# A change to a kernel

A Trainium2 kernel in raw Bass. Each change is traced through the code before it is run; then its result is given, and at the end why.

## The inputs

From the reference program:

~~~python
D_MODEL = 2048
BATCH = 1
SEQ = 256
DEPTH = 1
HEAD_DIM = 128
A_Q_HEADS = 8
A_KV_HEADS = 2
A_GROUP = A_Q_HEADS // A_KV_HEADS
WINDOW = 128
A_BLOCK = 128
B_HEADS = 8
GRID_W = 64
WIN_H = 8
WIN_W = 16
Q_COL_BLOCK = 16
K_COL_SPAN = Q_COL_BLOCK + WIN_W
D_FF = 5632
CONV_W = 3
ROPE_THETA = 10000.0
EPS = 1e-6
NEG = -1e30
A_Q_DIM = A_Q_HEADS * HEAD_DIM
A_KV_DIM = A_KV_HEADS * HEAD_DIM
B_DIM = B_HEADS * HEAD_DIM
IN_SPLITS = [A_Q_DIM, A_KV_DIM, A_KV_DIM, B_DIM, B_DIM, B_DIM, D_MODEL, D_MODEL]
IN_COLS = sum(IN_SPLITS)
NSA_HEADS = 8
NSA_KV_GROUPS = 2
NSA_HG = NSA_HEADS // NSA_KV_GROUPS
NSA_DK = 128
NSA_WIDTH = NSA_HEADS * NSA_DK
KV_W = NSA_KV_GROUPS * NSA_DK
CMP_BLOCK = 32
CMP_STRIDE = 16
SEL_BLOCK = 64
SEL_TOPN = 16
WINDOW_2 = 512
Q_BLOCK = 128
FORCE = 1e4
NEG_2 = -1e30
RET_HEADS = 4
RET_DK = 256
RET_DV = 256
RET_WIDTH = RET_HEADS * RET_DV
RET_CHUNK = 128
ROPE_BASE = 10000.0
GN_EPS = 1e-6
MIX_WIDTH = NSA_WIDTH + RET_WIDTH
T5_BUCKETS = 32
def setup_inputs(seed=0):
    out = dict(first_inputs(seed))
    for name, value in second_inputs(seed + 1).items():
        if name != "x":
            out[name + "_2"] = value
    return out
def setup_inputs(seed=0):
    import zlib
    import numpy as np
    out = dict(_drawn_inputs(seed))
    spreads = {}
    factors = {'norm_mix': 7.425,
     'a_q_norm': 8.0,
     'a_k_norm': 8.0,
     'a_sink': 8.0,
     'b_q_norm': 8.0,
     'b_k_norm': 8.0,
     'b_rpb': 3.307,
     'conv_b': 40.488,
     'cmp_pe_k_2': 64.0,
     'cmp_b1_k_2': 200.0,
     'cmp_b1_v_2': 200.0,
     'norm_ffn': 8.0,
     'norm_mix_pre_2': 4.097,
     'cmp_w1_k_2': 4.323,
     'cmp_w2_k_2': 4.268,
     'cmp_pe_v_2': 38.485,
     't5_bias_2': 7.441,
     'norm_mix_post_2': 51.546,
     'norm_mlp_pre_2': 39.886,
     'norm_mlp_post_2': 53.074}
    for name, (base, spread) in spreads.items():
        noise = np.random.default_rng([zlib.crc32(name.encode()), seed]).standard_normal(out[name].shape)
        drawn = base * np.exp(spread * noise) if base else spread * noise
        out[name] = __import__('jax').numpy.asarray(drawn.astype(out[name].dtype))
    for name, factor in factors.items():
        out[name] = (out[name] * factor).astype(out[name].dtype)
    return out
~~~

## The kernel

This version passes the check below. Parts that the changes do not touch are left out, as marked.

~~~python
import math
import numpy as np
import concourse.bass as bass
from concourse import mybir
F32 = mybir.dt.float32
F32R = mybir.dt.float32r
ACT = mybir.ActivationFunctionType
ALU = mybir.AluOpType
AX = mybir.AxisListType
P = 128
SEQ = 256
NT = SEQ // P
D = 2048
KC = D // P
DFF1 = 5632
DFF2 = 8192
EPS = 1e-6
# ... lines 18 to 20 left out
COLS = 512
RAW_SLOTS = 4
SPLIT_SLOTS = 4
AHEAD = 3
# ... lines 25 to 28 left out
RET_BLOCKS = 8
N_GATES = 24
RET_HEADS, RET_D = 4, 256
NCMP, CMP_BLOCK, CMP_STRIDE = 15, 32, 16
UP1_PASSES = [(0, 4), (4, 4), (8, 3)]
UP2_PASSES = 4
# ... lines 35 to 48 left out
S_RET = S_IN2 + 8 * IN2_BLOCKS
S_OUT2 = S_RET + 8 * RET_BLOCKS
S_UP2, S_DOWN2 = [], []
# ... lines 52 to 56 left out
N_STEPS = _s
# ... lines 58 to 63 left out
R_RET = R_IN2 + IN2_BLOCKS
R_OUT2 = R_RET + RET_BLOCKS
R_DOWN2 = [R_OUT2 + 4 + 4 * i for i in range(UP2_PASSES)]
# ... lines 67 to 71 left out
C_UP2 = [22 + 4 * i for i in range(UP2_PASSES)]
T_MERGE, T_FFN1, T_MIX2, T_RETO, T_MLP2 = 0, 8, 16, 24, 28
Q_GAIN = {"mix1": 0, "ffn1": 16, "mix2": 32, "mlp2": 48}
Q_BQ, Q_BK = 64, 65
Q_CONVW = 66
Q_CONVB = Q_CONVW + 3 * 88
Q_B1K = Q_CONVB + 88
Q_B1V = Q_B1K + 1
Q_PEK = Q_B1V + 1
Q_PEV = Q_PEK + CMP_BLOCK
# ... lines 82 to 87 stand in the diff
    def __init__(self, eng, sem):
        self.eng, self.sem, self.n, self.past = eng, sem, 0, 0
# ... lines 90 to 94 left out
    def link(self, ins):
        self.n += 1
        ins.then_inc(self.sem, 1)
        self.eng.wait_ge(self.sem, self.past + self.n)
def shape_constants():
# ... lines 100 to 104 left out
    def tiles(m):
# ... lines 106 to 148 left out
def build(nc, a, out, scratch, scratch_cols, scratch_scales):
# ... lines 150 to 154 left out
    x_rows = at("x_rows", [P, NT, D], 0)
    ot = at("ot", [P, KC, SEQ], 0)
    raw = [at(f"raw{i}", [P, 4, COLS], 16 + 8 * i) for i in range(RAW_SLOTS)]
    wh = [at(f"wh{i}", [P, 2, COLS], 48 + 4 * i, F32R) for i in range(SPLIT_SLOTS)]
    wl = [at(f"wl{i}", [P, 2, COLS], 64 + 4 * i, F32R) for i in range(SPLIT_SLOTS)]
    ha = at("ha", [P, KC, 2, SEQ], 80, F32R)
    hb = at("hb", [P, KC, 2, SEQ], 112, F32R)
# ... lines 162 to 179 left out
    rows = at("rows", [P, NT, D], 148)
# ... lines 181 to 185 left out
    y_rows = rows
    gain_row = at("gain_row", [P, D], 184)
# ... lines 188 to 228 left out
    ident = at("ident", [P, P], small)
    par = at("par", [P, Q_COLS], small + 0.5)
    sums = at("sums", [P, 16], small + 2.5)
    rstd = at("rstd", [P, 16], small + 2.5625)
    neghalf = at("neghalf", [P, 32], small + 2.625)
# ... lines 234 to 245 left out
    squares = at("squares", [P, COLS], 218)
    part = at("part", [P, 6, NT, 4], small + 3.625)
# ... lines 248 to 250 left out
    last_gained = at("last_gained", [P, NT, COLS], 16)
    unused = at("unused", [P, 4], small + 3.5625)
    rsb = at("rsb", [P, 2, 4], small + 3.5)
    psum = nc.alloc_psum_tensor("psum", [P, 8, COLS], F32)
# ... lines 255 to 273 stand in the diff
    bias_in = [nc.alloc_semaphore(f"bias_in{i}") for i in range(2)]
    t5_bias_in = [nc.alloc_semaphore(f"t5_bias_in{i}") for i in range(2)]
# ... lines 276 to 279 left out
    (hi_done, lo_done, mm_done, row_free, chan_free) = (
        sem[n] for n in ("hi_done", "lo_done", "mm_done", "row_free", "chan_free"))
# ... lines 282 to 293 left out
    QK_BANK, SC_BANK, PT_BANK, O_BANK = 4, 5, 6, 7
    def row_bank(g):
        for first in R_DOWN1[:2] + R_DOWN2:
            if first <= g < first + 4:
                return 2 * (g - first)
        return 6 if g == R_OUT1 + 3 else 2 * (g % 2)
    def fill_bank(F):
        return 4 + F % 2 if F in (T_FFN1 + 6, T_FFN1 + 7) else 4 + F % 4
# ... lines 302 to 308 left out
    def _(sp):
# ... lines 310 to 352 left out
        for u in range(4, 12):
            b, j = u // 4, u % 4
            weight_load(u, 0, w_in[:, 4 * j:4 * j + 4, b * COLS:(b + 1) * COLS])
            if b == 1:
                cols = slice(j * COLS, (j + 1) * COLS)
                sp.dma_start(x_rows[:, :, cols], x_view[:, :, cols]).then_inc(x_rows_in[j], 16)
            elif j == 0:
                sp.dma_start(ident[:], a["ident"]).then_inc(sem["ident_in"], 16)
# ... lines 361 to 388 left out
                weight_load(S_BRANCH // 2 + j, i, w[:, 4 * (j % 2):4 * (j % 2) + 4, bass.ds(i * COLS, COLS)])
# ... lines 390 to 397 stand in the diff
            sp.wait_ge(sem["scales_out"], 32 * (use + 1))
            sp.dma_start(rstd_row[:], bass.AP(scratch_scales.tensor, SEQ * use, [[0, P], [1, SEQ]])
                         ).then_inc(sem["rstd_row_ok"], 16)
        wu = view("w_up")
        for (j0, n), su, sd in zip(UP1_PASSES, S_UP1, S_DOWN1):
            peeled = 0
            if j0 == 0:
# ... lines 405 to 411 stand in the diff
                    col = (j // 4) * DFF1 + (j0 + peeled) * COLS
                    u = su // 2 + j
                    sp.wait_ge(lo_done, 2 * (u - RAW_SLOTS) + 2 + 16 * i)
                    sp.dma_start(raw[u % RAW_SLOTS][:], wu[:, 4 * (j % 4):4 * (j % 4) + 4,
                                                           bass.ds(i * COLS + col, COLS)]
# ... lines 417 to 447 left out
                sp.wait_ge(sem["t5_rows_ok"], 1)
                sp.dma_start(scratch, t5_rows[:]).then_inc(sem["t5_st"], 16)
                sp.wait_ge(sem["t5_cols_ok"], 1)
                sp.dma_start(scratch_cols.rearrange("(c p) h -> p c h", p=P), t5_cols[:]).then_inc(sem["t5_st"], 16)
            if u == 12:
                sp.wait_ge(sem["t5_st"], 32)
                sp.dma_start(cmp_dist[:], bass.AP(scratch_cols.tensor, 8, [[8, P], [128, 23], [1, 8]])
                             ).then_inc(sem["cmp_dist_in"], 16)
# ... lines 456 to 460 left out
        def t5_bias(h):
# ... lines 462 to 464 left out
                sp.wait_ge(sem["t5_mm"], 2)
            for t in range(NT):
                src = bass.AP(scratch.tensor, 512 * h + P * t + 1, [[1, P], [1, SEQ]])
# ... lines 468 to 479 left out
        for j in range(4):
            weight_load(S_OUT2 // 2 + j, 0, w_out2[:, 4 * j:4 * j + 4, 0:COLS])
        sp.wait_ge(sem["at_osb"], outs_before(NH))
        sp.dma_start(gain_row[:], bass.AP(a["norm_mix_post_2"].tensor, 0, [[0, P], [1, D]])
                     ).then_inc(sem["grow_in"], 16)
        column_blocks(S_OUT2 + 8, "w_out_2", 0, 4, COLS, 3)
# ... lines 486 to 492 stand in the diff
            if p == UP2_PASSES - 1:
                sp.wait_ge(sem["gained"], 4)
                sp.wait_ge(row_free, FREE + R_OUT2 + 4)
                sp.dma_start(gain_row[:], bass.AP(a["norm_mlp_post_2"].tensor, 0, [[0, P], [1, D]])
# ... lines 497 to 510 stand in the diff
        pool.memset(neghalf[:], -0.5).then_inc(sem["consts_set"], 1)
        for i in range(FREE):
            pool.memset(unused[:, i:i + 1], 0.0).then_inc(row_free, 1)
            pool.memset(unused[:, 2 + i:3 + i], 0.0).then_inc(chan_free, 1)
        pool.wait_ge(sem["consts_set"], 1)
        def inverse_root(dst, src, scale, n, done):
            chain.link(pool.tensor_scalar(dst, src, scale, EPS, ALU.mult, ALU.add))
            pool.tensor_tensor(dst, dst, neghalf[:, 0:n], ALU.pow).then_inc(done, 1)
        def norm(n):
            pool.wait_ge(sem["norm_ss"], 8 * n + 8)
# ... lines 521 to 532 stand in the diff
        pool.wait_ge(sem["near_in"], 16)
        def masked_bias(h):
            pool.wait_ge(bias_in[h % 2], 64 * (h // 2 + 1))
            pool.tensor_tensor(bias[h % 2][:], bias[h % 2][:], near[:], ALU.add).then_inc(sem["bias_ok"], 1)
# ... lines 537 to 544 left out
        for p in range(2):
            pool.memset(u_pad[p][:, :, 0:1], 0.0).then_inc(sem["cmask_in"], 1)
            pool.memset(u_pad[p][:, :, SEQ + 1:SEQ + 2], 0.0).then_inc(sem["cmask_in"], 1)
        norm(2)
# ... lines 549 to 557 stand in the diff
        def ahead(step, i=0, m=0):
            q = step + AHEAD
            if q < 8 and q % 2 == 0:
                act.wait_ge(raw_first[q // 2], 16)
            else:
                act.wait_ge(raw_in[q // 2 % RAW_SLOTS], 16 * (q // 8 + 1) + 16 * m * i)
            if q >= SPLIT_SLOTS:
                act.wait_ge(mm_done, q - SPLIT_SLOTS + 1 + 8 * m * i)
            act.activation(wh[q % SPLIT_SLOTS][:], raw[q // 2 % RAW_SLOTS][:, 2 * (q % 2):2 * (q % 2) + 2, :],
                           ACT.Copy).then_inc(hi_done, 1)
        def row_blocks(step0, g0, n, per, evac, extra=None):
            if per != 8 or extra:
                for b in range(n):
                    for j in range(per):
                        ahead(step0 + per * b + j)
                        if extra:
                            extra(b, j)
                    evac(b, g0 + b, step0 + per * (b + 1), 0, 0)
                return
            if n % 2:
                for j in range(8):
                    ahead(step0 + j)
                evac(0, g0, step0 + 8, 0, 0)
            with act.Fori(0, n // 2) as i:
                for b in (n % 2, n % 2 + 1):
                    for j in range(8):
                        ahead(step0 + 8 * b + j, i, 2)
                    evac(b, g0 + b, step0 + 8 * (b + 1), i, 2)
        def copy_rows(dst, n, b0=0):
            def evac(b, g, end, i, m):
                act.wait_ge(mm_done, end + 8 * m * i)
                for t in range(NT):
                    ins = act.activation(dst[:, b + b0 + m * i, t, :], psum[:, 2 * (g % 2) + t, :], ACT.Copy,
                                         scale=rstd[:, 2 * n + t:2 * n + t + 1])
# ... lines 592 to 598 left out
                    act.wait_ge(sem["norm_ss"], 8 * n + 2 * c + t)
                act.activation(squares[:], src[:, t, c * COLS:(c + 1) * COLS], ACT.Square,
                               accum_out=part[:, n, t, c:c + 1]).then_inc(sem["norm_ss"], 1)
        def fill_hi(dst, fill0, f, gain):
            F = fill0 + f
            act.wait_ge(sem["tr_full"], F + 1)
            for k in (2 * f, 2 * f + 1):
                ins = act.activation(dst[:, k, 0, :], psum[:, fill_bank(F), SEQ * (k % 2):SEQ * (k % 2) + SEQ],
                                     ACT.Copy, scale=par[:, Q_GAIN[gain] + k:Q_GAIN[gain] + k + 1])
            ins.then_inc(sem["tr_hi"], 1)
# ... lines 609 to 670 left out
        act.wait_ge(sem["consts_set"], 1)
        act.activation(squares[:, 0:32], neghalf[:], ACT.Copy).then_inc(sem["act_warm"], 1)
        act.wait_ge(sem["act_warm"], 1)
# ... lines 674 to 691 left out
                act.wait_ge(sem["norm_rs"], 1)
# ... lines 693 to 700 left out
                           ).then_inc(sem["ot_hi"], 1)
# ... lines 702 to 710 left out
        def merged_hi(n):
            for f in range(2):
                F = T_MERGE + 2 * n + f
                act.wait_ge(sem["tr_full"], F + 1)
                act.activation(hb[:, 2 * (F - T_MERGE):2 * (F - T_MERGE) + 2, 0, :],
                               psum[:, 4 + F % 4, :].rearrange("p (a b) -> p a b", a=2), ACT.Copy
                               ).then_inc(sem["tr_hi"], 1)
# ... lines 718 to 730 left out
                    ins.then_inc(sem["sig_done"], 1)
# ... lines 732 to 736 left out
        row_blocks(S_OUT1, R_OUT1, 4, 8, no_evac, extra=out1_hook)
        def up1_stage(p, j, v, pair, i):
            if j == 0:
                act.wait_ge(sem["cmask_in"], 4)
# ... lines 741 to 790 left out
        def pair(bank, n=2 * SEQ, rows=P):
# ... lines 792 to 802 left out
                act.wait_ge(sem["t5_mm"], 2)
                act.activation(t5_cols[:].rearrange("p c h -> p (c h)"), psum[:, 6, 0:32], ACT.Copy
                               ).then_inc(sem["t5_cols_ok"], 1)
# ... lines 806 to 816 left out
                               ).then_inc(sem["hid_copied"], 1)
# ... lines 818 to 824 left out
                act.wait_ge(sem["hid_tr"], 1)
# ... lines 826 to 845 left out
                act.wait_ge(sem["kall_mm"], 1)
                act.wait_ge(sem["t5_st"], 32)
                act.activation(k_all[:, 0:2, :], pair(4), ACT.Copy).then_inc(sem["kall_ok"], 1)
# ... lines 849 to 855 left out
                    act.wait_ge(sem["norm_rs"], 3)
# ... lines 857 to 861 left out
                act.wait_ge(sem["kall_mm"], 2)
                act.activation(k_all[:, 2:4, :], pair(4), ACT.Copy).then_inc(sem["kall_ok"], 1)
# ... lines 864 to 881 left out
                               ).then_inc(sem["ot_hi"], 1)
            if s % 8 == 7:
                copy_rows(ret, 2)(s // 8, R_RET + s // 8, S_RET + s + 1, 0, 0)
        def mix_stage(b, j):
            if b:
                if j == 4:
                    sum_squares(3, rows, b - 1)
                return
            if j == 0:
                act.wait_ge(row_free, FREE + R_RET + RET_BLOCKS)
                act.activation(ret[:, 7, :, :], ret[:, 7, :, :], ACT.Silu).then_inc(sem["silu_g"], 1)
            if j in (1, 4):
                for f in range(2 * (j == 4), 2 * (j == 4) + 2):
                    F = T_RETO + f
# ... lines 896 to 914 stand in the diff
                act.activation(u_sum[:], psum[:, 4 * (c % 2):4 * (c % 2) + 4, 0:SEQ], ACT.Copy
                               ).then_inc(sem["usum_done"], 1)
            if j == 3:
                act.wait_ge(sem["act_ready"], 11 + c + 1 + 4 * i)
                act.activation(ha[:, 4 * (c % 4):4 * (c % 4) + 4, 0, :], u_act[:], ACT.Copy).then_inc(sem["hb_hi"], 1)
# ... lines 920 to 930 stand in the diff
                    if 1 <= b < 5:
                        up2_stage(j, 4 * p + b - 1, i)
# ... lines 933 to 949 stand in the diff
    @block.vector
    def _(dve):
        chain = Chain(dve, sem["dve_chain"])
        def ahead(step, i=0, m=0):
            q = step + AHEAD
            dve.wait_ge(hi_done, q + 1 + 8 * m * i)
            dve.tensor_tensor(wl[q % SPLIT_SLOTS][:], raw[q // 2 % RAW_SLOTS][:, 2 * (q % 2):2 * (q % 2) + 2, :],
                              wh[q % SPLIT_SLOTS][:].bitcast(F32), ALU.subtract).then_inc(lo_done, 1)
        def row_blocks(step0, g0, n, per, evac, extra=None):
            if per != 8 or extra or n == 4:
                for b in range(n):
                    for j in range(per):
                        ahead(step0 + per * b + j)
                        if extra:
                            extra(b, j)
                    evac(b, g0 + b, step0 + per * (b + 1), 0, 0)
                return
            if n % 2:
                for j in range(8):
                    ahead(step0 + j)
                evac(0, g0, step0 + 8, 0, 0)
            with dve.Fori(0, n // 2) as i:
                for b in (n % 2, n % 2 + 1):
                    for j in range(8):
                        ahead(step0 + 8 * b + j, i, 2)
                    evac(b, g0 + b, step0 + 8 * (b + 1), i, 2)
        def no_evac(b, g, end, i, m):
            pass
        def fill_lo(dst, fill0, f, gain):
            F = fill0 + f
            dve.wait_ge(sem["tr_hi"], F + 1)
            for k in (2 * f, 2 * f + 1):
                col = Q_GAIN[gain] + k
                ins = dve.scalar_tensor_tensor(
                    dst[:, k, 1, :], psum[:, fill_bank(F), SEQ * (k % 2):SEQ * (k % 2) + SEQ], par[:, col:col + 1],
                    dst[:, k, 0, :].bitcast(F32), ALU.mult, ALU.subtract)
            ins.then_inc(sem["tr_lo"], 1)
# ... lines 987 to 990 left out
            dve.wait_ge(sem["tr_hi"], F + 1)
            dve.tensor_tensor(dst[:, :, 1, :], psum[:, 4 + F % 4, :].rearrange("p (a b) -> p a b", a=2),
                              dst[:, :, 0, :].bitcast(F32), ALU.subtract).then_inc(sem["tr_lo"], 1)
# ... lines 994 to 1114 left out
            dve.wait_ge(sem["ot_hi"], c + 1)
            dve.tensor_tensor(ha[:, 2 * c:2 * c + 2, 1, :], ot[:, 2 * c:2 * c + 2, :],
                              ha[:, 2 * c:2 * c + 2, 0, :].bitcast(F32), ALU.subtract).then_inc(sem["ot_lo"], 1)
# ... lines 1118 to 1145 left out
            dve.wait_ge(sem["sig_done"], n + 1)
            if n >= 2:
                dve.wait_ge(sem["tr_full"], T_MERGE + 2 * n - 2)
# ... lines 1149 to 1160 left out
                              ).then_inc(sem["merge_rows"], 1)
        def add_rows(dst, add=True):
# ... lines 1163 to 1177 left out
        row_blocks(S_OUT1, R_OUT1, 4, 8, add_rows(x_rows), extra=enter_ffn1)
# ... lines 1179 to 1252 left out
                dve.wait_ge(sem["t5_in"], 80)
                dve.wait_ge(sem["t5_mm"], 1)
                dve.tensor_tensor(t5_rows[:], psum[0:8, 7, :], t5_ahead[:], ALU.add).then_inc(sem["t5_rows_ok"], 1)
# ... lines 1256 to 1270 left out
                dve.wait_ge(sem["cmp_dist_in"], 16)
# ... lines 1272 to 1328 left out
        for s in range(8 * RET_BLOCKS):
# ... lines 1330 to 1356 left out
            if 58 <= s < 62:
                c = s - 58
                dve.wait_ge(sem["ot_hi"], 8 + c + 1)
                dve.tensor_tensor(ha[:, 2 * c:2 * c + 2, 1, :], mix_t[:, 2 * c:2 * c + 2, :],
                                  ha[:, 2 * c:2 * c + 2, 0, :].bitcast(F32), ALU.subtract).then_inc(sem["ot_lo"], 1)
        def gain_rows(n, c, loads):
            dve.wait_ge(sem["norm_ss"], 8 * n + 2 * c + 2)
            dve.wait_ge(sem["grow_in"], 16 * loads)
            cols = slice(c * COLS, (c + 1) * COLS)
# ... lines 1366 to 1387 stand in the diff
                normalised(3)
            if j == 1:
                gated(2)
                gated(3)
# ... lines 1392 to 1416 stand in the diff
                dve.tensor_tensor(u_sum[:], psum[:, 4 * (c % 2):4 * (c % 2) + 4, SEQ:2 * SEQ], u_sum[:], ALU.add
                                  ).then_inc(chan_free, 1)
            if j == 1:
                dve.wait_ge(chan_free, FREE + C_UP2[0] + c + 1 + 4 * i)
# ... lines 1421 to 1427 left out
            if j == 4:
                dve.wait_ge(sem["hb_hi"], 11 + c + 1 + 4 * i)
                h = ha[:, 4 * (c % 4):4 * (c % 4) + 4, :, :]
                dve.tensor_tensor(h[:, :, 1, :], u_act[:], h[:, :, 0, :].bitcast(F32), ALU.subtract
                                  ).then_inc(sem["hb_lo"], 1)
# ... lines 1433 to 1460 stand in the diff
        ff2_pass(0)
# ... lines 1462 to 1484 stand in the diff
            if q == 0:
                pe.wait_ge(sem["lo_first"], 1)
            else:
                pe.wait_ge(lo_done, q + 1 + 8 * m * i)
            s = q % SPLIT_SLOTS
            for c in range(2):
                if q == 0 and c == 1:
                    pe.wait_ge(lo_done, 1)
                for t in range(NT):
                    acc = psum[:, row_bank(g) + t, :]
                    hi = src[:, chunks[c], 0, t * P:(t + 1) * P]
                    lo = src[:, chunks[c], 1, t * P:(t + 1) * P]
                    pe.matmul(acc, hi, wh[s][:, c, :], start=first and c == 0, stop=False)
# ... lines 1498 to 1503 stand in the diff
                for j in range(per):
                    if ready:
                        ready(j)
                    rows_step(q0 + j, i, m, src, (2 * j, 2 * j + 1), g, j == 0, j == per - 1)
                    if extra:
                        extra(b, j)
            if per != 8 or extra or n == 4:
                for b in range(n):
                    one(b, g0 + b, step0 + per * b, 0, 0)
                return
            if n % 2:
                one(0, g0, step0, 0, 0)
            with pe.Fori(0, n // 2) as i:
                for b in (n % 2, n % 2 + 1):
                    one(b, g0 + b, step0 + 8 * b, i, 2)
        def channel_step(q, i, m, v, j, src):
# ... lines 1520 to 1544 left out
                pe.wait_ge(sem["tr_lo"], F - 1 if F in (T_FFN1 + 6, T_FFN1 + 7) else F - 3)
# ... lines 1546 to 1548 left out
            ins.then_inc(sem["tr_full"], 1)
# ... lines 1550 to 1561 left out
            return lambda j: pe.wait_ge(sem["tr_lo"], fill0 + j + 1)
# ... lines 1563 to 1594 left out
                    pe.wait_ge(sem["kall_ok"], 1 if kind == "slc" else 2)
# ... lines 1596 to 1640 left out
                        pe.wait_ge(sem["ot_lo"], 4 * br + j + 1)
# ... lines 1642 to 1647 left out
                    pe.wait_ge(sem["merge_rows"], n)
# ... lines 1649 to 1654 left out
                pe.wait_ge(sem["merge_rows"], 4)
# ... lines 1656 to 1658 left out
                pe.wait_ge(sem["tr_lo"], T_FFN1 + 4)
            enter_ffn1(b, j)
        row_blocks(S_OUT1, R_OUT1, 4, 8, hb, split_by(T_MERGE), extra=out1_hook)
# ... lines 1662 to 1670 left out
        def first_pair(step0, c0, src, fill0, rows_early, rows_before, extra):
            pe.wait_ge(row_free, FREE + rows_early)
            pe.wait_ge(chan_free, FREE + c0 - 1)
            for j in range(8):
                pe.wait_ge(sem["tr_lo"], fill0 + j + 1)
                channel_step(step0 + j, 0, 0, 0, j, src)
                extra(j)
            pe.wait_ge(row_free, FREE + rows_before)
            pe.wait_ge(chan_free, FREE + c0)
            for j in range(8):
                channel_step(step0 + 8 + j, 0, 0, 1, j, src)
        def hb_by(base, per_count):
            return lambda j: pe.wait_ge(sem["hb_lo"], base + (2 * j + 1) // 4 + 1)
# ... lines 1684 to 1716 left out
        def four_transposes(bank, src, rows=P):
# ... lines 1718 to 1727 left out
                pe.wait_ge(sem["tr_lo"], T_MIX2 + j + 1)
# ... lines 1729 to 1735 left out
                pe.wait_ge(sem["t5_in"], 80)
                pe.matmul(psum[0:8, 7, :], t5_tab[:], t5_up[:], start=True, stop=True).then_inc(sem["t5_mm"], 1)
# ... lines 1738 to 1740 left out
                ins.then_inc(sem["t5_mm"], 1)
# ... lines 1742 to 1748 left out
                pe.wait_ge(sem["t5_rows_ok"], 1)
# ... lines 1750 to 1770 left out
                pe.wait_ge(sem["t5_cols_ok"], 1)
# ... lines 1772 to 1776 left out
                pe.wait_ge(sem["hid_copied"], 2)
# ... lines 1778 to 1780 left out
                ins.then_inc(sem["hid_tr"], 1)
# ... lines 1782 to 1810 left out
                four_transposes(4, lambda c, t: proj2[:, 3, t, c * HD:(c + 1) * HD]).then_inc(sem["kall_mm"], 1)
# ... lines 1812 to 1816 left out
                        pe.wait_ge(sem["kall_ok"], 1)
# ... lines 1818 to 1867 left out
                four_transposes(4, lambda c, t: proj2[:, 4, t, c * HD:(c + 1) * HD]).then_inc(sem["kall_mm"], 1)
# ... lines 1869 to 1873 left out
        def ret_fills(f0):
            pe.wait_ge(sem["ro_ok"], RET_HEADS if f0 else 1)
            pe.wait_ge(sem["ro_gated"], f0 + 2)
            for f in (f0, f0 + 1):
                transposes(T_RETO + f, lambda c, t: ret_o[:, t, (2 * f + c) * P:(2 * f + c + 1) * P])
        def mix_ready(j):
            if j < 4:
                pe.wait_ge(sem["ot_lo"], 8 + j + 1)
# ... lines 1882 to 1899 stand in the diff
            channel_blocks(S_UP2[p] + 16 * peeled, C_UP2[p] + 2 * peeled, 2 - peeled, hb, rows_before)
            pe.wait_ge(chan_free, FREE + C_UP2[p] + 3)
            for b in range(4):
                g = R_DOWN2[p] + b
# ... lines 1904 to 1912 stand in the diff
DRAM_INPUTS = ["x", "w_in", "a_q_norm", "a_k_norm", "a_sink", "b_rpb", "w_branch_a", "w_branch_b", "w_out", "w_up",
               "w_down", "w_in_2", "cmp_w1_k_2", "cmp_w2_k_2", "cmp_w1_v_2", "cmp_w2_v_2", "t5_bias_2", "w_out_2",
               "norm_mix_post_2", "w_up_2", "w_down_2", "norm_mlp_post_2"]
def kernel(**inputs):
# ... lines 1917 to 1927 left out
    scratch = nc.dram_tensor("distance_rows", (8, 512), F32, kind="Internal").ap()
# ... lines 1929 to 1933 left out
~~~

## The check

Each version is built for the chip and then run in the instruction-level simulator with its race detector on. The run must end, and the outputs must be finite and agree with the reference within bounds. A version can fail by a data race, a semaphore race, a deadlock, NaN or inf, wrong values, a read of memory that it has not written, or a refusal by the build. The simulator fills memory that was never written with NaN and refuses most reads of bytes that still belong to an earlier tile.

## Change 1, to the kernel above

~~~diff
--- before.py
+++ after.py
@@ -82,6 +82,7 @@
 Q_COLS = Q_PEV + CMP_BLOCK
 SLOT = 3
 RET_START = SLOT * 17
+FIRST_FILLS = 3
 FREE = 2
 KB = 1024
 class Chain:
@@ -255,19 +256,18 @@
     names = """
       par_in par_rest warm_set raw_k0 xt_hi xt_lo ident_in hi_first lo_first cos1_in sin1_in again_in band_in near_in sink_in xre_in
       hi_done lo_done mm_done row_free chan_free
-      act_chain dve_chain pool_chain pe_chain consts_set act_warm
+      act_chain dve_chain pool_chain consts_set act_warm
       norm_ss norm_rs tr_full tr_hi tr_lo scales_out rstd_row_ok gained
       an_ss an_rs a_ready bn_ss bn_rs bn_ok
       bias_ok at_qk at_qksb at_sc at_s at_nm at_p at_pn at_pt at_ptsb at_o at_osb
-      sig_done merge_rows ot_hi ot_lo x_ready
+      sig_done merge_rows ot_hi ot_lo
       half_ok u_scaled tap_done conv_mid conv_done silu_done act_ready hb_hi hb_lo usum_done
-      row_done
       wg_in wg_hi wg_lo gate_mm gate_half gate_sum gate_tr gate_ok
-      t5_in t5_mm t5_rows_ok t5_cols_ok t5_st cmp_dist_in cb_ok hid_copied hid_tr kall_mm kall_ok
+      t5_in t5_mm t5_rows_ok t5_cols_ok t5_st cmp_dist_in hid_copied hid_tr kall_mm kall_ok
       kvt_mm kvt_ok qall_mm qall_ok cin_ok w2_in hid_mm hid_ok kv_mm kv_ok
       cs_mm cs_ok cs_exp cs_p cpt_mm cpt_ok
       rtab_in rope_ok silu_g rq_mm rq_ok rk_mm rk_ok rs_mm rp_ok ro_mm ro_stat ro_rs ro_ok ro_gated
-      post_ok last_gained y_first var_ok grow_in out_in y_rows_ok cmask_in sync_bank
+      first_tile post_first tile0_full tile0_hi tile0_lo post_ok last_gained y_last var_ok grow_in out_in cmask_in
     """.split()
     sem = {n: nc.alloc_semaphore(n) for n in names}
     raw_in = [nc.alloc_semaphore(f"raw_in{i}") for i in range(RAW_SLOTS)]
@@ -390,8 +390,8 @@
         sp.wait_ge(sem["ot_lo"], 8)
         sp.dma_start(x_rows[:], x_view).then_inc(sem["xre_in"], 16)
         column_blocks(S_OUT1, "w_out", 0, 4, 0, 4)
-        def scale_row(n, use):
-            sp.wait_ge(sem["norm_rs"], n + 1)
+        def scale_row(n, use, roots):
+            sp.wait_ge(sem["norm_rs"], roots)
             for t in range(NT):
                 to = bass.AP(scratch_scales.tensor, SEQ * use + P * t, [[1, P], [1, 1]])
                 sp.dma_start(to, rstd[:, 2 * n + t:2 * n + t + 1]).then_inc(sem["scales_out"], 16)
@@ -405,7 +405,7 @@
                 for j in range(8):
                     weight_load(su // 2 + j, 0, wu[:, 4 * (j % 4):4 * (j % 4) + 4,
                                                    j // 4 * DFF1:j // 4 * DFF1 + COLS])
-                scale_row(1, 0)
+                scale_row(1, 0, 2)
                 su, peeled = su + 16, 1
             with sp.Fori(0, n - peeled) as i:
                 for j in range(8):
@@ -486,7 +486,7 @@
         for p in range(UP2_PASSES):
             if p == 0:
                 column_blocks(S_UP2[0], "w_up_2", 0, 4, 0, 2)
-                scale_row(4, 1)
+                scale_row(4, 1, 6)
                 column_blocks(S_UP2[0] + 16, "w_up_2", 0, 4, 2 * COLS, 2)
             else:
                 column_blocks(S_UP2[p], "w_up_2", 0, 4, 4 * p * COLS, 4)
@@ -497,14 +497,15 @@
                              ).then_inc(sem["grow_in"], 16)
             column_blocks(S_DOWN2[p], "w_down_2", 16 * p, 4, 0, 4)
         o = out.rearrange("o (t p) n -> p (o t) n", p=P)
-        for c in range(3):
-            sp.wait_ge(sem["post_ok"], 8 + c + 1)
+        sp.wait_ge(sem["post_ok"], 8 + 3)
+        sp.dma_start(o[:, 0, 0:3 * COLS], x_rows[:, 0, 0:3 * COLS]).then_inc(sem["out_in"], 16)
+        sp.wait_ge(sem["post_ok"], 8 + 4)
+        sp.dma_start(o[:, 0, 3 * COLS:], x_rows[:, 0, 3 * COLS:]).then_inc(sem["out_in"], 16)
+        for c in range(4):
             cols = slice(c * COLS, (c + 1) * COLS)
-            sp.dma_start(o[:, :, cols], x_rows[:, :, cols]).then_inc(sem["out_in"], 16)
-        for t in range(NT):
-            sp.wait_ge(sem["post_ok"], 11 + t + 1)
-            sp.dma_start(o[:, t, 3 * COLS:], x_rows[:, t, 3 * COLS:]).then_inc(sem["out_in"], 16)
-        sp.wait_ge(sem["out_in"], 16 * 5)
+            sp.wait_ge(sem["post_ok"], 12 + c + 1)
+            sp.dma_start(o[:, 1, cols], x_rows[:, 1, cols]).then_inc(sem["out_in"], 16)
+        sp.wait_ge(sem["out_in"], 16 * 6)
     @block.gpsimd
     def _(pool):
         chain = Chain(pool, sem["pool_chain"])
@@ -521,12 +522,12 @@
             chain.link(pool.tensor_tensor(pairs[:], part[:, n, :, 0:2], part[:, n, :, 2:4], ALU.add))
             chain.link(pool.tensor_tensor(sums[:, 2 * n:2 * n + 2], pairs[:, :, 0], pairs[:, :, 1], ALU.add))
             inverse_root(rstd[:, 2 * n:2 * n + 2], sums[:, 2 * n:2 * n + 2], 1.0 / D, 2, sem["norm_rs"])
-        def late_root(n, count):
-            pool.wait_ge(sem["norm_ss"], 8 * n + 6)
-            pool.tensor_tensor(unused[:, 0:2], neghalf[:, 0:2], neghalf[:, 0:2], ALU.mult)
+        def late_root(n, count, tiles):
+            pool.wait_ge(sem["norm_ss"], 8 * n + 6 + tiles[0])
+            chain.link(pool.tensor_tensor(unused[:, 0:2], neghalf[:, 0:2], neghalf[:, 0:2], ALU.mult))
             pool.wait_ge(sem["var_ok"], count)
-            r = rstd[:, 2 * n:2 * n + 2]
-            pool.tensor_tensor(r, r, neghalf[:, 0:2], ALU.pow).then_inc(sem["norm_rs"], 1)
+            r = rstd[:, 2 * n + tiles[0]:2 * n + tiles[-1] + 1]
+            pool.tensor_tensor(r, r, neghalf[:, 0:len(tiles)], ALU.pow).then_inc(sem["norm_rs"], 1)
         norm(0)
         pool.wait_ge(sem["an_ss"], 1)
         inverse_root(rsq[:, 0:24], ssq[:, 0:24], 1.0 / HD, 24, sem["an_rs"])
@@ -549,9 +550,11 @@
         for r in range(RET_HEADS):
             pool.wait_ge(sem["ro_stat"], r + 1)
             inverse_root(grs[:, r % 2, :], bag[:, r % 2, :, 1], 1.0, 2, sem["ro_rs"])
-        late_root(3, 1)
+        for t in range(NT):
+            late_root(3, 1 + t, (t,))
         norm(4)
-        late_root(5, 2)
+        for t in range(NT):
+            late_root(5, 3 + t, (t,))
     @block.scalar
     def _(act):
         chain = Chain(act, sem["act_chain"])
@@ -896,19 +899,41 @@
                     act.wait_ge(sem["tr_full"], F + 1)
                     act.activation(ha[:, 8 + 2 * f:10 + 2 * f, 0, :], pair(4 + F % 4), ACT.Copy
                                    ).then_inc(sem["tr_hi"], 1)
-        def mix_rows(b, g, end, i, m):
-            act.wait_ge(mm_done, end)
-            if b == 3:
-                for t in range(NT):
-                    act.wait_ge(sem["norm_ss"], 8 * 3 + 6 + t)
-                    if t:
-                        act.wait_ge(sem["gained"], 4)
-                    act.activation(squares[:], psum[:, 2 * (g % 2) + t, :], ACT.Square,
-                                   accum_out=part[:, 3, t, 3:4]).then_inc(sem["norm_ss"], 1)
-                return
-            act.activation(rows[:, :, b * COLS:(b + 1) * COLS], psum[:, 2 * (g % 2):2 * (g % 2) + 2, :],
-                           ACT.Copy).then_inc(row_free, 1)
-        row_blocks(S_OUT2, R_OUT2, 4, 8, mix_rows, extra=mix_stage)
+        def mix_rows(b):
+            act.wait_ge(mm_done, S_OUT2 + 8 * (b + 1))
+            bank = row_bank(R_OUT2 + b)
+            act.activation(rows[:, :, b * COLS:(b + 1) * COLS], psum[:, bank:bank + 2, :], ACT.Copy
+                           ).then_inc(row_free, 1)
+        def mix_square(t):
+            act.wait_ge(sem["norm_ss"], 8 * 3 + 6 + t)
+            act.activation(squares[:], psum[:, row_bank(R_OUT2 + 3) + t, :], ACT.Square,
+                           accum_out=part[:, 3, t, 3:4]).then_inc(sem["norm_ss"], 1)
+        def tile_hi(f, t):
+            act.wait_ge(*((sem["tr_full"], T_MLP2 + f + 1) if t else (sem["tile0_full"], f + 1)))
+            for k in (2 * f, 2 * f + 1):
+                col = SEQ * (k % 2) + P * t
+                ins = act.activation(hb[:, k, 0, P * t:P * t + P], psum[:, fill_bank(T_MLP2 + f), col:col + P],
+                                     ACT.Copy, scale=par[:, Q_GAIN["mlp2"] + k:Q_GAIN["mlp2"] + k + 1])
+            ins.then_inc(sem["tr_hi" if t else "tile0_hi"], 1)
+        for b in range(4):
+            for j in range(8 if b < 3 else 5):
+                ahead(S_OUT2 + 8 * b + j)
+                mix_stage(b, j)
+            if b < 3:
+                mix_rows(b)
+        act.wait_ge(sem["first_tile"], 1)
+        mix_square(0)
+        ahead(S_OUT2 + 29)
+        tile_hi(0, 0)
+        ahead(S_OUT2 + 30)
+        tile_hi(1, 0)
+        tile_hi(2, 0)
+        ahead(S_OUT2 + 31)
+        act.wait_ge(mm_done, S_OUT2 + 32)
+        mix_square(1)
+        ahead(S_UP2[0])
+        for f in range(FIRST_FILLS):
+            tile_hi(f, 1)
         def up2_stage(j, c, i):
             if j == 0:
                 act.wait_ge(mm_done, S_UP2[0] + 8 * (c % 4 + 1) + 64 * (c // 4) + 64 * i)
@@ -920,11 +945,11 @@
         def ff2_pass(p, i=0):
             for b in range(8):
                 for j in range(8):
-                    if S_UP2[p] + 8 * b + j + AHEAD < N_STEPS:
+                    if S_UP2[p] + 8 * b + j + AHEAD < N_STEPS and (p, b, j) != (0, 0, 0):
                         ahead(S_UP2[p] + 8 * b + j, i, 8)
                     if p == 0 and b == 0:
-                        if j < 6:
-                            fill_hi(hb, T_MLP2, 2 + j, "mlp2")
+                        if j < 5:
+                            fill_hi(hb, T_MLP2, FIRST_FILLS + j, "mlp2")
                         if 2 <= j < 6:
                             act.wait_ge(sem["post_ok"], 2 * (j - 2) + 2)
                             sum_squares(4, x_rows, j - 2)
@@ -933,17 +958,12 @@
                     if p == UP2_PASSES - 1 and b > 4 and j == 4:
                         act.wait_ge(row_free, FREE + R_DOWN2[p] + b - 4)
                         sum_squares(5, y_rows, b - 5)
-        fill_hi(hb, T_MLP2, 0, "mlp2")
-        fill_hi(hb, T_MLP2, 1, "mlp2")
         ff2_pass(0)
         with act.Fori(0, UP2_PASSES - 2) as i:
             ff2_pass(1, i)
         ff2_pass(UP2_PASSES - 1)
         for t in range(NT):
-            if t:
-                act.wait_ge(row_free, FREE + R_DOWN2[-1] + 4)
-            else:
-                act.wait_ge(sem["y_first"], 1)
+            act.wait_ge(sem["y_last"], t + 1)
             act.wait_ge(sem["norm_ss"], 8 * 5 + 6 + t)
             act.activation(squares[:], y_rows[:, t, 3 * COLS:], ACT.Square, accum_out=part[:, 5, t, 3:4]
                            ).then_inc(sem["norm_ss"], 1)
@@ -1366,22 +1386,14 @@
             dve.tensor_tensor(rows[:, :, cols], rows[:, :, cols],
                               gain_row[:, cols].unsqueeze(1).to_broadcast([P, NT, COLS]), ALU.mult
                               ).then_inc(sem["gained"], 1)
-        def mean_square(n):
-            dve.wait_ge(sem["norm_ss"], 8 * n + 8)
-            r = rstd[:, 2 * n:2 * n + 2]
-            chain.link(dve.reduce_sum(sums[:, 2 * n:2 * n + 2], part[:, n, :, :], AX.X))
-            dve.tensor_scalar(r, sums[:, 2 * n:2 * n + 2], 1.0 / D, EPS, ALU.mult, ALU.add
-                              ).then_inc(sem["var_ok"], 1)
         def add_normed(n, cols, tiles=range(NT)):
             for t in tiles:
                 ins = dve.scalar_tensor_tensor(x_rows[:, t, cols], rows[:, t, cols], rstd[:, 2 * n + t:2 * n + t + 1],
                                                x_rows[:, t, cols], ALU.mult, ALU.add)
             ins.then_inc(sem["post_ok"], 1)
-        def add_mixed(f):
-            add_normed(3, slice(f * SEQ, (f + 1) * SEQ))
         def mix_stage(b, j):
             if b:
-                if j == 6:
+                if j == (4 if b == 3 else 6):
                     gain_rows(3, b - 1, 1)
                 return
             if j == 0:
@@ -1392,25 +1404,56 @@
             if j in (2, 5):
                 for f in range(2 * (j == 5), 2 * (j == 5) + 2):
                     plain_lo(ha[:, 8 + 2 * f:10 + 2 * f], T_RETO + f)
-        row_blocks(S_OUT2, R_OUT2, 4, 8, no_evac, extra=mix_stage)
-        last = 2 * ((R_OUT2 + 3) % 2)
-        dve.wait_ge(mm_done, S_OUT2 + 32)
-        dve.wait_ge(sem["grow_in"], 16)
-        dve.tensor_tensor(rows[:, 1, 3 * COLS:], psum[:, last + 1, :], gain_row[:, 3 * COLS:], ALU.mult
-                          ).then_inc(sem["gained"], 1)
-        dve.wait_ge(sem["norm_ss"], 8 * 3 + 7)
-        dve.tensor_tensor(rows[:, 0, 3 * COLS:], psum[:, last, :], gain_row[:, 3 * COLS:], ALU.mult
-                          ).then_inc(row_free, 1)
-        mean_square(3)
+        last = slice(3 * COLS, D)
+        def tile_mean_square(n, t):
+            dve.wait_ge(sem["norm_ss"], 8 * n + 6 + t + 1)
+            r = rstd[:, 2 * n + t:2 * n + t + 1]
+            chain.link(dve.reduce_sum(sums[:, 2 * n + t:2 * n + t + 1], part[:, n, t, :], AX.X))
+            dve.tensor_scalar(r, sums[:, 2 * n + t:2 * n + t + 1], 1.0 / D, EPS, ALU.mult, ALU.add
+                              ).then_inc(sem["var_ok"], 1)
+        def mix_columns(t):
+            tile_mean_square(3, t)
+            dve.tensor_tensor(rows[:, t, last], psum[:, row_bank(R_OUT2 + 3) + t, :], gain_row[:, last], ALU.mult
+                              ).then_inc(row_free if t else sem["gained"], 1)
+        def add_tile(f, t):
+            cols = slice(f * SEQ, (f + 1) * SEQ)
+            dve.scalar_tensor_tensor(x_rows[:, t, cols], rows[:, t, cols], rstd[:, 6 + t:7 + t],
+                                     x_rows[:, t, cols], ALU.mult, ALU.add
+                                     ).then_inc(sem["post_ok" if t else "post_first"], 1)
+        def tile_lo(f, t):
+            dve.wait_ge(*((sem["tr_hi"], T_MLP2 + f + 1) if t else (sem["tile0_hi"], f + 1)))
+            for k in (2 * f, 2 * f + 1):
+                col = SEQ * (k % 2) + P * t
+                gain = Q_GAIN["mlp2"] + k
+                ins = dve.scalar_tensor_tensor(
+                    hb[:, k, 1, P * t:P * t + P], psum[:, fill_bank(T_MLP2 + f), col:col + P], par[:, gain:gain + 1],
+                    hb[:, k, 0, P * t:P * t + P].bitcast(F32), ALU.mult, ALU.subtract)
+            ins.then_inc(sem["tr_lo" if t else "tile0_lo"], 1)
+        for b in range(4):
+            for j in range(8 if b < 3 else 5):
+                ahead(S_OUT2 + 8 * b + j)
+                mix_stage(b, j)
+        mix_columns(0)
+        ahead(S_OUT2 + 29)
         dve.wait_ge(sem["norm_rs"], 4)
         dve.wait_ge(sem["gained"], 4)
+        for f in range(FIRST_FILLS):
+            add_tile(f, 0)
+        ahead(S_OUT2 + 30)
+        tile_lo(0, 0)
+        ahead(S_OUT2 + 31)
+        tile_lo(1, 0)
+        tile_lo(2, 0)
+        mix_columns(1)
+        add_tile(3, 0)
+        dve.wait_ge(sem["norm_rs"], 5)
         dve.wait_ge(row_free, FREE + R_OUT2 + 4)
-        add_mixed(0)
-        add_mixed(1)
-        add_mixed(2)
-        fill_lo(hb, T_MLP2, 0, "mlp2")
-        add_mixed(3)
-        fill_lo(hb, T_MLP2, 1, "mlp2")
+        for f in range(FIRST_FILLS):
+            add_tile(f, 1)
+        ahead(S_UP2[0])
+        for f in range(FIRST_FILLS):
+            tile_lo(f, 1)
+        add_tile(3, 1)
         def up2_stage(j, c, i):
             if j == 0:
                 dve.wait_ge(sem["usum_done"], c + 1 + 4 * i)
@@ -1433,28 +1476,24 @@
         def ff2_pass(p, i=0):
             for b in range(8):
                 for j in range(8):
-                    if S_UP2[p] + 8 * b + j + AHEAD < N_STEPS:
+                    if S_UP2[p] + 8 * b + j + AHEAD < N_STEPS and (p, b, j) != (0, 0, 0):
                         ahead(S_UP2[p] + 8 * b + j, i, 8)
                     if p == 0 and b == 0:
-                        if j < 6:
-                            fill_lo(hb, T_MLP2, 2 + j, "mlp2")
+                        if j < 5:
+                            fill_lo(hb, T_MLP2, FIRST_FILLS + j, "mlp2")
                         if j < 4:
-                            add_mixed(4 + j)
+                            add_tile(4 + j, 0)
+                            add_tile(4 + j, 1)
                     if 1 <= b < 5:
                         up2_stage(j, 4 * p + b - 1, i)
                     if p == UP2_PASSES - 1 and b > 4 and j == 6:
                         gain_rows(5, b - 5, 2)
-                if b >= 4:
+                if 4 <= b < 7 or (b == 7 and p < UP2_PASSES - 1):
                     g = R_DOWN2[p] + b - 4
                     cols = slice((b - 4) * COLS, (b - 3) * COLS)
                     dve.wait_ge(mm_done, S_UP2[p] + 8 * b + 8 + 64 * i)
                     acc = psum[:, row_bank(g):row_bank(g) + 2, :]
-                    if g == R_DOWN2[-1] + 3:
-                        dve.tensor_tensor(y_rows[:, 0, cols], acc[:, 0, :], y_rows[:, 0, cols], ALU.add
-                                          ).then_inc(sem["y_first"], 1)
-                        dve.tensor_tensor(y_rows[:, 1, cols], acc[:, 1, :], y_rows[:, 1, cols], ALU.add
-                                          ).then_inc(row_free, 1)
-                    elif p == 0:
+                    if p == 0:
                         dve.tensor_copy(y_rows[:, :, cols], acc).then_inc(row_free, 1)
                     else:
                         dve.tensor_tensor(y_rows[:, :, cols], acc, y_rows[:, :, cols], ALU.add).then_inc(row_free, 1)
@@ -1462,23 +1501,34 @@
         with dve.Fori(0, UP2_PASSES - 2) as i:
             ff2_pass(1, i)
         ff2_pass(UP2_PASSES - 1)
-        last = slice(3 * COLS, D)
-        dve.wait_ge(sem["y_first"], 1)
         dve.wait_ge(sem["grow_in"], 32)
-        dve.tensor_tensor(last_gained[:, 0, :], rows[:, 0, last], gain_row[:, last], ALU.mult
-                          ).then_inc(sem["last_gained"], 1)
-        mean_square(5)
-        dve.wait_ge(row_free, FREE + R_DOWN2[-1] + 4)
-        dve.tensor_tensor(last_gained[:, 1, :], rows[:, 1, last], gain_row[:, last], ALU.mult
-                          ).then_inc(sem["last_gained"], 1)
-        dve.wait_ge(sem["norm_rs"], 6)
         dve.wait_ge(sem["gained"], 7)
-        for c in range(3):
-            add_normed(5, slice(c * COLS, (c + 1) * COLS))
-        dve.wait_ge(sem["last_gained"], 2)
-        for t in range(NT):
+        def last_columns(t):
+            if t == 0:
+                dve.wait_ge(sem["first_tile"], 2)
+            else:
+                dve.wait_ge(mm_done, N_STEPS)
+            dve.tensor_tensor(y_rows[:, t, last], psum[:, row_bank(R_DOWN2[-1] + 3) + t, :], y_rows[:, t, last],
+                              ALU.add).then_inc(sem["y_last"], 1)
+            dve.wait_ge(sem["y_last"], t + 1)
+            dve.tensor_tensor(last_gained[:, t, :], y_rows[:, t, last], gain_row[:, last], ALU.mult
+                              ).then_inc(sem["last_gained"], 1)
+        def add_last(t):
+            dve.wait_ge(sem["last_gained"], t + 1)
             dve.scalar_tensor_tensor(x_rows[:, t, last], last_gained[:, t, :], rstd[:, 10 + t:11 + t],
                                      x_rows[:, t, last], ALU.mult, ALU.add).then_inc(sem["post_ok"], 1)
+        last_columns(0)
+        tile_mean_square(5, 0)
+        dve.wait_ge(sem["norm_rs"], 7)
+        for c in range(3):
+            add_normed(5, slice(c * COLS, (c + 1) * COLS), (0,))
+        last_columns(1)
+        add_last(0)
+        tile_mean_square(5, 1)
+        dve.wait_ge(sem["norm_rs"], 8)
+        for c in range(3):
+            add_normed(5, slice(c * COLS, (c + 1) * COLS), (1,))
+        add_last(1)
     @block.tensor
     def _(pe):
         def rows_step(q, i, m, src, chunks, g, first, last):
@@ -1498,6 +1548,25 @@
                     pe.matmul(acc, hi, wl[s][:, c, :], start=False, stop=False)
                     ins = pe.matmul(acc, lo, wh[s][:, c, :], start=False, stop=last and c == 1)
             ins.then_inc(mm_done, 1)
+        def tile_by_tile(q0, src, g, ready, extra=None):
+            for t in range(NT):
+                acc = psum[:, row_bank(g) + t, :]
+                for j in range(4, 8):
+                    if t == 0:
+                        ready(j)
+                        pe.wait_ge(lo_done, q0 + j + 1)
+                    s = (q0 + j) % SPLIT_SLOTS
+                    for c in range(2):
+                        hi, lo = (src[:, 2 * j + c, part, t * P:(t + 1) * P] for part in range(2))
+                        pe.matmul(acc, hi, wh[s][:, c, :], start=False, stop=False)
+                        pe.matmul(acc, hi, wl[s][:, c, :], start=False, stop=False)
+                        ins = pe.matmul(acc, lo, wh[s][:, c, :], start=False, stop=j == 7 and c == 1)
+                    if t:
+                        ins.then_inc(mm_done, 1)
+                        if extra:
+                            extra(j)
+                if t == 0:
+                    ins.then_inc(sem["first_tile"], 1)
         def row_blocks(step0, g0, n, per, src, ready=None, extra=None):
             def one(b, g, q0, i, m):
                 pe.wait_ge(row_free, g + 1 + m * i)
@@ -1882,18 +1951,74 @@
             else:
                 pe.wait_ge(sem["tr_lo"], T_RETO + j - 4 + 1)
         ret_fills(0)
-        row_blocks(S_OUT2, R_OUT2, 4, 8, ha, mix_ready,
-                   extra=lambda b, j: ret_fills(2) if (b, j) == (0, 3) else None)
+        def first_tile_fill(f):
+            pe.wait_ge(sem["tr_lo"], T_MLP2 + f - 3)
+            pe.wait_ge(sem["post_first"], f + 1)
+            for c in range(2):
+                col = (2 * f + c) * P
+                ins = pe.transpose(psum[:, fill_bank(T_MLP2 + f), SEQ * c:SEQ * c + P], x_rows[:, 0, col:col + P], ident[:])
+            ins.then_inc(sem["tile0_full"], 1)
+        def second_tile_fill(f):
+            pe.wait_ge(sem["tile0_lo"], f + 1)
+            pe.wait_ge(sem["post_ok"], f + 1)
+            for c in range(2):
+                col = (2 * f + c) * P
+                ins = pe.transpose(psum[:, fill_bank(T_MLP2 + f), SEQ * c + P:SEQ * c + 2 * P], x_rows[:, 1, col:col + P],
+                                   ident[:])
+            ins.then_inc(sem["tr_full"], 1)
         def mixed_fill(f):
             pe.wait_ge(sem["post_ok"], f + 1)
             x_fill(T_MLP2, f)
-        for f in range(3):
-            mixed_fill(f)
-        pe.wait_ge(sem["norm_ss"], 32)
-        def later_groups(j):
+        def first_fills(j):
+            if j == 6:
+                for f in range(FIRST_FILLS):
+                    first_tile_fill(f)
+        for b in range(4):
+            g = R_OUT2 + b
+            pe.wait_ge(row_free, g + 1)
+            for j in range(8 if b < 3 else 4):
+                mix_ready(j)
+                rows_step(S_OUT2 + 8 * b + j, 0, 0, ha, (2 * j, 2 * j + 1), g, j == 0, j == 7)
+                if (b, j) == (0, 3):
+                    ret_fills(2)
+        tile_by_tile(S_OUT2 + 24, ha, R_OUT2 + 3, mix_ready, first_fills)
+        def up2_part(j, t, columns):
+            s = (S_UP2[0] + j) % SPLIT_SLOTS
+            rows_t = slice(P * t, P * t + P)
+            for c in range(2):
+                for d in columns:
+                    pe.matmul(psum[:, d, :].rearrange("p (a b) -> p a b", a=2)[:, :, rows_t],
+                              wh[s][:, c, P * d:P * d + P], hb[:, 2 * j + c, :, rows_t],
+                              start=(t, j, c) == (0, 0, 0), stop=False)
+            for c in range(2):
+                for d in columns:
+                    ins = pe.matmul(psum[:, d, rows_t], wl[s][:, c, P * d:P * d + P], hb[:, 2 * j + c, 0, rows_t],
+                                    start=False, stop=False)
+            return ins
+        pe.wait_ge(row_free, FREE + R_OUT2 + 3)
+        pe.wait_ge(sem["gained"], 4)
+        pe.wait_ge(chan_free, FREE + C_UP2[0] - 1)
+        for j in range(FIRST_FILLS):
+            pe.wait_ge(lo_done, S_UP2[0] + j + 1)
+            pe.wait_ge(sem["tile0_lo"], j + 1)
+            up2_part(j, 0, range(3))
+        second_tile_fill(0)
+        pe.wait_ge(row_free, FREE + R_OUT2 + 4)
+        for j in range(FIRST_FILLS):
+            up2_part(j, 0, (3,))
+        for f in range(1, FIRST_FILLS):
+            second_tile_fill(f)
+        for j in range(8):
+            pe.wait_ge(sem["tr_lo"], T_MLP2 + j + 1)
+            if j < FIRST_FILLS:
+                up2_part(j, 1, range(4)).then_inc(mm_done, 1)
+            else:
+                channel_step(S_UP2[0] + j, 0, 0, 0, j, hb)
             if j < 5:
-                mixed_fill(3 + j)
-        first_pair(S_UP2[0], C_UP2[0], hb, T_MLP2, R_OUT2 + 4, R_OUT2 + 4, later_groups)
+                mixed_fill(FIRST_FILLS + j)
+        pe.wait_ge(chan_free, FREE + C_UP2[0])
+        for j in range(8):
+            channel_step(S_UP2[0] + 8 + j, 0, 0, 1, j, hb)
         rows_before = R_OUT2 + 4
         for p in range(UP2_PASSES):
             peeled = 1 if p == 0 else 0
@@ -1904,9 +2029,12 @@
                 pe.wait_ge(row_free, g + 1)
                 if b == 2:
                     pe.wait_ge(chan_free, FREE + C_UP2[p] + 4)
-                for j in range(8):
+                ends = g == R_DOWN2[-1] + 3
+                for j in range(4 if ends else 8):
                     hb_by(11 + 4 * p, 4)(j)
                     rows_step(S_DOWN2[p] + 8 * b + j, 0, 0, ha, (2 * j, 2 * j + 1), g, j == 0, j == 7)
+                if ends:
+                    tile_by_tile(S_DOWN2[p] + 8 * b, ha, g, hb_by(11 + 4 * p, 4))
             rows_before = R_DOWN2[p] + 4
     block.__exit__(None, None, None)
 CONST_SHAPES = shape_constants()
~~~

### Trace

1. Hunks in diff order.
 - Adds `FIRST_FILLS = 3`.
 - Semaphore list: adds `first_tile post_first tile0_full tile0_hi tile0_lo y_last`; drops `pe_chain x_ready row_done cb_ok y_first y_rows_ok sync_bank`.
 - SP: `scale_row` takes an explicit `norm_rs` count; output becomes 6 DMAs split by tile.
 - Pool: `late_root` runs per tile for norms 3 and 5.
 - ACT: OUT2 is unrolled; adds `mix_square`, `tile_hi`, `first_tile` and `y_last` waits; fills in `ff2_pass` start at 3.
 - DVE: `tile_mean_square`, `mix_columns`, `add_tile`, `tile_lo`, `last_columns`, `add_last`.
 - PE: `tile_by_tile`, split fills, `up2_part` into banks 0..3.

2. Which banks hold the last OUT2 block? `row_bank` gives `2 * (g % 2)` there, and the definitions of R_IN2 and IN2_BLOCKS are left out. A likely count is 17 input blocks and 8 branch blocks, so R_OUT1 = 25. Then R_DOWN1 = 29, 33, 37, R_IN2 = 41, 5 blocks before R_RET = 46, and R_OUT2 = 54. Block 57 then uses banks 2 and 3, and block 56 banks 0 and 1. The early `range(3)` needs exactly this, and the special bank 6 for R_OUT1+3 = 28 fits the count.

3. Weight slots in `tile_by_tile`, with S = S_OUT2. Steps S+28..S+31 must all be present for tile 0. ACT and DVE run `ahead` up to S+28, producing q = S+31. ACT needs mm_done S+28, which `rows_step` gives at j = 3. Tile 0 waits `lo_done` S+29..S+32. The slots stay held until tile 1 increments mm_done step by step, so slot S+28 is reused only at mm_done S+29. No slot is overwritten early, and there is no cycle.

4. Accumulation in bank 2, then bank 3. Steps j = 0..3 start both banks; the later matmuls use start=False, and stop comes at j = 7, c = 1 for each tile. `first_tile` rides on the last tile 0 matmul. TensorE matmuls complete in program order per the Trainium skill's TensorE page, so bank 2 is complete.

5. Do ACT and DVE meet in bank 2? ACT `mix_square(0)` waits first_tile 1 and norm_ss 30, then raises it to 31. DVE `mix_columns(0)` waits norm_ss 31 before its bank 2 read. For bank 3, ACT waits mm_done S+32 and DVE norm_ss 32. PE writes bank 3 during the bank 2 reads, a different bank. `gain_row` was awaited in `gain_rows(3, ...)`, so dropping the later grow_in wait exposes nothing.

6. Can PE's stop inside the extra at j = 6 hang? PE has then posted mm_done S+31. It waits post_first 1..3. DVE needs norm_ss 31, hi_done S+33, norm_rs 4 and gained 4. ACT reaches `ahead(S_OUT2 + 29)` with mm_done S+29. Pool needs norm_ss 30 and var_ok 1, both posted. DVE's `gained` is raised by `mix_columns(0)` itself to 4. Thus post_first reaches 3 and PE goes on to j = 7. ACT's `tile_hi(0,0)` only needs tile0_full 1, and its `ahead` calls need mm_done S+30 and S+31. The interleave advances.

7. Fill banks: T_MLP2 = 28, so fills 0..2 use banks 4..6. `first_tile_fill` waits tr_lo 25, 26, 27, which are the consumers of F = 24, 25, 26 in the same banks. `second_tile_fill(f)` waits tile0_lo f+1; that DVE read itself followed tile0_hi, so neither reader is in the bank. Its columns SEQ*c+P.. are disjoint from tile 0's, and `tile_hi(f,1)` follows tr_full. The hb halves also do not overlap.

8. UP2 into banks 0..3. Banks 0 and 1 wait row_free R_OUT2+3 plus FREE. Bank 2 waits gained 4, raised by the DVE read that followed ACT's. Bank 3 waits row_free FREE+R_OUT2+4, raised by `mix_columns(1)` after norm_ss 32. The removed `norm_ss 32` wait is covered.

9. Does `start=(t, j, c) == (0, 0, 0)` lose tile 1? Each bank d gets one start, bank 3 in its own later calls. The PSUM page states that start clears the bits of the whole 2 KiB bank over the written quadrants. Tile 0 sets columns 0:128 and 256:384. Tile 1's first matmul meets clear bits at 128:256 and 384:512 and overwrites, then accumulates. No second start erases tile 0. The wl pass writes only half a = 0, matching u_sum's two halves. `channel_step` itself is not printed; for j = 3..7 it is entered with the same arguments as before.

10. UP2 progress. PE needs lo_done S+33..S+35, produced by DVE at 29, 30, 31. DVE then waits norm_ss 32, norm_rs 5 and row_free, all reachable after mm_done S+32. post_ok reaches 3. PE's second fills let ACT and DVE complete `tile_hi/lo(f,1)`. `add_tile(3,1)` gives post_ok 4, so `mixed_fill(3)` passes. At j = 1 fill 4 needs post_ok 5, which DVE posts in ff2 j = 0 after fill_lo(3), whose fill exists already. At j = 4, fill 7 needs post_ok 8, posted at DVE j = 3. The skipped ahead for (0,0,0) was issued earlier, so hi_done and lo_done keep their counts.

11. Does a skipped wait expose rows? `add_tile(6..7, t)` reads the last columns: tile 0 through gained 4, tile 1 through row_free R_OUT2+4, both awaited by DVE. ACT's sum_squares(4) waits post_ok 2, 4, 6, 8, each posted on tile 1 after tile 0 of the same f on the strict FIFO VectorE queue. SP's second gain_row load waits gained 4 and the row_free of `mix_columns(1)`, so both tile reads precede it.

12. Root counts. norm_rs: norms 0, 1, 2 give 3; tiles of 3 give 4, 5; norm 4 gives 6; tiles of 5 give 7, 8. SP waits 2 and 6; DVE 4, 5, 7, 8. var_ok runs 1..4, matching `1 + t` and `3 + t`. The two per-tile scratch writes to `unused` are ordered by `chain.link`.

13. The end. R_DOWN2[-1]+3 uses banks 6 and 7. DVE reads 6 after first_tile 2 while PE writes 7, then waits mm_done N_STEPS. The last `ahead` needs mm_done N_STEPS-4, supplied at j = 3. ACT waits y_last 1, 2 and norm_ss 46, 47. `last_gained` overlays raw0, but all weights were split before first_tile 2. The y_last self-wait orders the sum before the gain. The final row_free increment vanished, and its ACT wait vanished too; the remaining printed one asks only +3.

14. Outputs: post_ok 9..11 for tile 0 columns 0..2, 12 for its last, 13..16 for tile 1. SP's waits 11, 12, 13..16 match, and 6 DMAs give 96. Every byte of both tiles is sent once.

15. Operands: the matmul output is [P, 2, 128] within one bank, with matching rhs [P, 2, 128] in F32R. Nothing new on Pool touches PSUM. Dropped semaphore names have no printed use; hidden lines cannot be checked.

16. The riskiest access is `up2_part` on banks 2 and 3 before the mix tail ends. `pe.wait_ge(sem["gained"], 4)` and the row_free wait at R_OUT2 + 4 close it, provided block 57's parity is as counted. No fault followed from the printed lines; the forecast is a pass.

Verdict before the run: it passes the check (chance of passing: 88 in 100).

### Result

The version passed the check. It also gave the right result on a Trainium2 chip.

## Why change 1 passed

A near version failed with a data race:

~~~text
PsumBankConflict: PSUM bank conflict (core 0): DVE READ(psum) and the earlier PE WRITE(psum) both use PSUM bank 6, partitions 0-31, and nothing orders them: the earlier instruction is PE instruction #12202 and engine DVE is only synchronized with PE instructions through #12182.
Prior Instruction I-19847 :  PE Matmult out=[dt.float32@psum_set+3072:[[4096, 128], [1, 512]]] in=[dt.float32r@wl3_62_set:[[1024, 128], [1, 512]], dt.float32r@ha_63_set+7168:[[8192, 128], [1, 128]]] start_tensor_calc=False stop_tensor_calc=False tile_size=(128, 128) tile_position=(0, 0) 
[cut]
~~~

From that version to this one:

~~~diff
--- before.py
+++ after.py
@@ -1506,5 +1506,5 @@
         def last_columns(t):
             if t == 0:
-                dve.wait_ge(sem["first_tile"], 1)
+                dve.wait_ge(sem["first_tile"], 2)
             else:
                 dve.wait_ge(mm_done, N_STEPS)
~~~

The easiest place to break is the semaphore shared by both tails. `tile_by_tile` runs twice, and each run does one `ins.then_inc(sem["first_tile"], 1)`: value 1 for the mix block, 2 for the final block. The last DVE read of bank 6 therefore needs `dve.wait_ge(sem["first_tile"], 2)`. The increment rides on tile 0's last matmul, and TensorE matmuls complete in order, so bank 6 is finished while PE writes bank 7.

The near version waited for 1, already met since the mix block. Its message shows the result: a DVE read against PE #12202, an unordered write of bank 6 (3072 / 512 = 6). The operand `ha` + 7168 is chunk 14, hi, tile 0, so j = 7, c = 0 of the final tail. That is the 20th of tile 0's 24 matmuls. DVE was ordered only through #12182, likely the last j = 3 matmul, reached through the `mm_done` wait in ACT's last `ahead` and the `hi_done` wait in DVE's.

The rule is the code's count plus the PSUM page's: two engines must not use one bank and quadrant at once. Elsewhere `row_free`, `gained` and the `norm_ss` order of ACT before DVE help guard the mix banks.

The trace in hindsight. The forecast was right. Step 13 decided it: "DVE reads 6 after first_tile 2 while PE writes 7" is the order that the near version lacks. It did not spell out that value 1 is stale from the mix block. Step 16 ranked `up2_part` as riskiest, a different place from the near fault; its waits do hold in the printed code. Step 2 rested on a guess, because `IN2_BLOCKS` and the branch block count are left out; steps 8 and 16 lean on that parity. Step 9 did not see `channel_step`. The pass settles those doubts for this build, as well as step 15's doubt about hidden uses of the dropped semaphores.

To carry over. When a helper that increments a never-reset semaphore is called a second time, check that each wait for the later call asks for the cumulative count. A threshold met by the first call orders nothing in the second, here a DVE read of a PSUM bank that PE still writes.
